# A change to a kernel

A Trainium2 kernel in raw Bass. Each change is traced through the code before it is run; then its result is given, and at the end why.

## The inputs

From the reference program:

~~~python
D_MODEL = 1024
BATCH = 1
SEQ = 1024
DEPTH = 2
CHUNK = 64
HEAD_DIM = 64
N_MIXERS = 2
SWA_Q_HEADS = 16
SWA_KV_HEADS = 4
SWA_WINDOW = 128
SWA_WIN_CHUNKS = SWA_WINDOW // CHUNK
FOX_HEADS = 16
FOX_QBLOCK = 128
D_FF = -(-8 * D_MODEL // (3 * 256)) * 256
ROPE_THETA = 10000.0
RMS_EPS = 1e-6
NEG_INF = -1e30
N_A_LAYERS = (DEPTH + 1) // 2
N_B_LAYERS = DEPTH // 2
kernel_name = "hybrid_swa_sink_fox_trunk"
_drawn_inputs = setup_inputs
def setup_inputs(seed: int = 0) -> dict:
    key = jax.random.key(seed)
    ks = jax.random.split(key, 16)
    f32 = jnp.float32
    D = D_MODEL
    swa_in_w = (SWA_Q_HEADS + 2 * SWA_KV_HEADS) * HEAD_DIM
    fox_in_w = 3 * FOX_HEADS * HEAD_DIM + FOX_HEADS
    x = jax.random.normal(ks[0], (BATCH, SEQ, D), f32)
    norm_mix = 1.0 + 0.05 * jax.random.normal(ks[1], (DEPTH, D), f32)
    norm_ffn = 1.0 + 0.05 * jax.random.normal(ks[2], (DEPTH, D), f32)
    swa_w_in = jax.random.normal(ks[3], (N_A_LAYERS, D, swa_in_w), f32) * D ** -0.5
    swa_sinks = jax.random.normal(ks[4], (N_A_LAYERS, SWA_Q_HEADS), f32)
    swa_w_out = jax.random.normal(ks[5], (N_A_LAYERS, SWA_Q_HEADS * HEAD_DIM, D), f32) * (SWA_Q_HEADS * HEAD_DIM) ** -0.5
    fox_w_in = jax.random.normal(ks[6], (N_B_LAYERS, D, fox_in_w), f32) * D ** -0.5
    fox_f_bias = (jnp.linspace(1.0, 6.0, FOX_HEADS, dtype=f32)[None, :]
                  + 0.1 * jax.random.normal(ks[7], (N_B_LAYERS, FOX_HEADS), f32))
    fox_w_out = jax.random.normal(ks[8], (N_B_LAYERS, FOX_HEADS * HEAD_DIM, D), f32) * (FOX_HEADS * HEAD_DIM) ** -0.5
    ffn_w_gate_up = jax.random.normal(ks[9], (DEPTH, D, 2 * D_FF), f32) * D ** -0.5
    ffn_w_down = jax.random.normal(ks[10], (DEPTH, D_FF, D), f32) * D_FF ** -0.5
    norm_final = 1.0 + 0.05 * jax.random.normal(ks[11], (D,), f32)
    return {"x": x, "norm_mix": norm_mix, "norm_ffn": norm_ffn,
            "swa_w_in": swa_w_in, "swa_sinks": swa_sinks, "swa_w_out": swa_w_out,
            "fox_w_in": fox_w_in, "fox_f_bias": fox_f_bias, "fox_w_out": fox_w_out,
            "ffn_w_gate_up": ffn_w_gate_up, "ffn_w_down": ffn_w_down,
            "norm_final": norm_final}
def setup_inputs(seed=0):
    import zlib
    import numpy as np
    out = dict(_drawn_inputs(seed))
    spreads = {}
    factors = {'swa_sinks': 8.0}
    for name, (base, spread) in spreads.items():
        noise = np.random.default_rng([zlib.crc32(name.encode()), seed]).standard_normal(out[name].shape)
        drawn = base * np.exp(spread * noise) if base else spread * noise
        out[name] = __import__('jax').numpy.asarray(drawn.astype(out[name].dtype))
    for name, factor in factors.items():
        out[name] = (out[name] * factor).astype(out[name].dtype)
    return out
~~~

## The kernel

This version passes the check below. Parts that the changes do not touch are left out, as marked.

~~~python
import numpy as np
from contextlib import ExitStack
import concourse.bass as bass
from concourse import mybir
FP32 = mybir.dt.float32
F32R = mybir.dt.float32r
BF16 = mybir.dt.bfloat16
ALU = mybir.AluOpType
ACT = mybir.ActivationFunctionType
AX = mybir.AxisListType
P = 128
SEQ = 1024
D = 1024
KD = D // P
TT = SEQ // P
HALF = SEQ // 2
# ... lines 17 to 19 left out
GQ = SWA_Q // SWA_KV
# ... lines 21 to 27 stand in the diff
FOX_IN = 3 * FOX_H * HD // P
# ... lines 29 to 31 left out
def trunk(nc, x, norm_mix, norm_ffn, swa_w_in, swa_sinks, swa_w_out, fox_w_in, fox_f_bias, fox_w_out,
          w_gate_up, w_down, norm_final, rope, masks, out):
    ctx = ExitStack()
    with ctx:
        base = (nc.sbuf_base + 63) // 64 * 64
        def at(name, kib, shape, dt=FP32):
            return nc.alloc_sbuf_tensor_at(name, shape, dt, offset=base + int(kib * 1024))
        x_t = at("x_t", 0, [P, KD, SEQ])
# ... lines 40 to 65 left out
        w_hi = [at(f"w_hi{i}", 104 + 4 * i, [P, KD, P], F32R) for i in range(2)]
        w_lo = [at(f"w_lo{i}", 112 + 4 * i, [P, KD, P], F32R) for i in range(2)]
# ... lines 68 to 77 left out
        hid_out = [at(f"hid_out{i}", 8 + 4 * i, [P, SEQ]) for i in range(2)]
        a_raw = [at(f"a_raw{i}", 32 + 8 * i, [P, 2, KD, P]) for i in range(2)]
        a_sum = [at(f"a_sum{i}", 48 + 2 * i, [P, KH, P]) for i in range(4)]
        a_hi = [at(f"a_hi{i}", 56 + 4 * i, [P, KH, P], F32R) for i in range(7)]
        a_lo = [at(f"a_lo{i}", 58 + 4 * i, [P, KH, P], F32R) for i in range(7)]
# ... lines 83 to 88 left out
        B_AT = (188, 172, 156, 140, 108, 132, 92)
        B_LO = (196, 180, 164, 148, 116, 124, 100)
        b_hi = [at(f"b_hi{i}", B_AT[i], [P, KH, HALF], F32R) for i in range(7)]
        b_lo = [at(f"b_lo{i}", B_LO[i], [P, KH, HALF], F32R) for i in range(7)]
        b_full = [None, None] + [at(f"b_full{i}", 100 if i == 2 else B_LO[i], [P, KH, HALF]) for i in range(2, 7)]
        n00, n10, n01 = [at(f"n{w}", k0, [P, KH, HALF]) for w, k0 in (("00", 124), ("10", 132), ("01", 92))]
        n11 = b_full[5]
# ... lines 96 to 104 stand in the diff
            t = nc.alloc_sbuf_tensor_at(name, shape, dt, offset=base + small_at[0], align_bytes=8)
# ... lines 106 to 133 left out
        psum = nc.alloc_psum_tensor("psum", [P, 8 * HALF], FP32)
        bank = [psum[:, i * HALF:(i + 1) * HALF] for i in range(8)]
        x_scr = nc.dram_tensor("x_scr", [P, KD, SEQ], FP32).ap()
# ... lines 137 to 142 stand in the diff
        w_loaded = [sem(f"w_loaded{i}") for i in range(2)]
        w_high = sem("w_high")
        w_split = sem("w_split")
        mm_done = sem("mm_done")
# ... lines 147 to 186 left out
        a_low = sem("a_low")
        prod_a = sem("prod_a")
        prod_b = sem("prod_b")
# ... lines 190 to 193 left out
        c_done = sem("c_done")
        silu_done = sem("silu_done")
        hid_done = sem("hid_done")
        hid_stored = [sem(f"hid_stored{i}") for i in range(2)]
        n_done = sem("n_done")
# ... lines 199 to 208 stand in the diff
        out_t = sem("out_t")
        out_ready = [sem(f"out_ready{i}") for i in range(2)]
        out_stored = [sem(f"out_stored{i}") for i in range(2)]
# ... lines 212 to 228 stand in the diff
            return bank[5] if k else start_ssq
# ... lines 230 to 236 left out
        def prod_at(r, i):
            return (prod_a, 2 * r + i + 1) if i < 2 else (prod_b, 5 * r + i - 1)
        def prod_bank(q, i):
            return bank[4 * q + P_BANK[i]]
        def a_block(q, i):
            if i in S_OF:
# ... lines 243 to 254 stand in the diff
        def half(h):
            return slice(h * HALF, (h + 1) * HALF)
# ... lines 257 to 373 left out
        dn_view = [w_down[i].rearrange("(k p) n -> p k n", p=P) for i in range(2)]
# ... lines 375 to 377 left out
        def _(sp):
            def load_w(c, p, src, n=KD, into=w_raw):
                wait(sp, w_split, c - 1)
                sp.dma_start(into[p][:, 0:n, :], src).then_inc(w_loaded[p], 16)
# ... lines 382 to 428 left out
            def load_a(layer, j, q):
                r = FT * layer + j
                wait(sp, a_low, NP * (r - 1))
                sp.dma_start(a_raw[q][:, 0, :, :], strip(gu_view[layer], j)).then_inc(a_loaded[q], 16)
                sp.dma_start(a_raw[q][:, 1, :, :], strip(gu_view[layer], FT + j)).then_inc(a_loaded[q], 16)
# ... lines 434 to 491 stand in the diff
                    sp.wait_ge(stored[0], 16 * FOX_H + 16)
                    sp.wait_ge(x_stored, 16 * (2 * KD + 1))
                    load_pair(a, 0, 0)
                sp.wait_ge(mm_done, 2 * (C_O1 if a.fox else C_O0))
# ... lines 496 to 568 left out
        def _(pool):
# ... lines 570 to 597 left out
            def weight_sums(r, q):
# ... lines 599 to 601 left out
                for n, (dst, in0, in1, op) in enumerate(((0, a10, a11, ALU.add), (1, a00, a10, ALU.subtract),
# ... lines 603 to 605 left out
                    wait(pool, a_summed, 4 * r + n)
                    nc.gpsimd.tensor_tensor(a_sum[dst][:, :, :], in0, in1, op).then_inc(a_summed, 1)
            def ffn_sums(layer):
                weight_sums(FT * layer + 1, 1)
# ... lines 610 to 615 stand in the diff
# ... lines 616 to 657 left out
# ... lines 658 to 668 stand in the diff
            def high(c, p):
                if isinstance(c, int) and c < SWA_IN:
                    act.wait_ge(w_scaled, c + 1)
                else:
                    act.wait_ge(w_loaded[p], 8 * (c - p) + 16)
                wait(act, mm_done, 2 * c - 2)
                nc.scalar.activation(w_hi[p][:, :, :], w_raw[p][:, :, :], ACT.Copy).then_inc(w_high, 1)
            def d_high(c, p):
                act.wait_ge(w_loaded[p], 8 * (c - p) + 16)
                wait(act, mm_done, 2 * c - 2)
                nc.scalar.activation(dw_hi[p][:, :, :], dw_raw[p][:, :, :], ACT.Copy).then_inc(w_high, 1)
            def norm_root(k, part=None):
                if k == 0:
                    act.wait_ge(start_sum, TT)
# ... lines 683 to 799 left out
            def update_ffn(c0, k, c_next=None):
                def pair(i, ahead):
                    for p in range(2):
                        c, m = c0 + 2 * i + p, 2 * i + p
                        for h in range(2):
                            act.wait_ge(evac_done, 2 * c + h + 1)
                            apart(act)
                            dst = (h_hi if c_next else x_fin)[:, bass.ds(m, 1), half(h)]
                            nc.scalar.activation(dst, x_t[:, bass.ds(m, 1), half(h)], ACT.Copy,
                                                 scale=gains[:, k + 1, bass.ds(m, 1)]).then_inc(hi_done, 1)
                            squares(m, k, h)
                        if c_next:
                            act.dma_start(x_scr[:, bass.ds(m, 1), :], x_t[:, bass.ds(m, 1), :]).then_inc(x_stored, 16)
                        if ahead:
                            d_high(c + 2, p)
                        elif c_next:
                            d_high(c_next + p, p)
                with act.Fori(0, KD // 2 - 1) as i:
                    pair(i, True)
                pair(KD // 2 - 1, False)
# ... lines 820 to 826 left out
            def block_high(layer, i):
                src = (n00, n10, b_full[2], b_full[3], b_full[4], n11, b_full[6])[i]
                if i < 2 or i == 5:
                    act.wait_ge(n_done, 4 * layer + (1, 2, 0, 0, 0, 4)[i])
# ... lines 831 to 843 stand in the diff
                wait(act, c_done, 4 * r - 3)
                nc.scalar.activation(p1_keep[:, :], bk(0), ACT.Copy).then_inc(p1_kept, 1)
# ... lines 846 to 851 left out
                wait(act, p57_kept, r)
                nc.scalar.activation(p5_keep[:, :], bk(2), ACT.Copy).then_inc(p5_kept, 1)
                if not last:
# ... lines 855 to 863 stand in the diff
                if not last:
# ... lines 865 to 879 stand in the diff
                for i in range(2):
                    weight_high(r0 + 1, 1, i)
# ... lines 882 to 886 left out
                with act.Fori(1, FT // 2 - 1) as i:
                    for q in range(2):
# ... lines 889 to 905 stand in the diff
                act.wait_ge(xin_t, t + 1)
                nc.scalar.activation(h_hi[here], ps, ACT.Copy)
                nc.scalar.activation(x_t[here], ps, ACT.Copy).then_inc(start_copy, 1)
# ... lines 909 to 923 left out
            act.wait_ge(x_stored, 16)
# ... lines 925 to 931 stand in the diff
            nc.scalar.activation(wf_hi, wf_raw[:, :, :], ACT.Copy).then_inc(gate_w, 1)
# ... lines 933 to 965 left out
            act.wait_ge(x_stored, 16 * (2 * KD + 1))
# ... lines 967 to 973 stand in the diff
                act.wait_ge(out_t, t + 1)
                nc.scalar.activation(out_tile[t][:, :], out_bank(t), ACT.Copy, scale=nat_y[:, t:t + 1])\
# ... lines 976 to 979 left out
        def _(dve):
            V = nc.vector
            def low(c, p):
                dve.wait_ge(w_high, c + 1)
                V.tensor_tensor(w_lo[p][:, :, :], w_raw[p][:, :, :], w_hi[p][:, :, :].bitcast(FP32), ALU.subtract)\
                    .then_inc(w_split, 1)
            def d_low(c, p):
                dve.wait_ge(w_high, c + 1)
                V.tensor_tensor(dw_lo[p][:, :, :], dw_raw[p][:, :, :], dw_hi[p][:, :, :].bitcast(FP32), ALU.subtract)\
                    .then_inc(w_split, 1)
            newton_at = [0]
            def step(ins):
# ... lines 992 to 1115 left out
            def add_strip(c, m, p):
                for h in range(2):
                    dve.wait_ge(mm_done, 2 * c + h + 1)
                    xs = x_t[:, bass.ds(m, 1), half(h)]
                    V.tensor_tensor(xs, bank[2 * p + h].unsqueeze(1), xs, ALU.add).then_inc(evac_done, 1)
# ... lines 1121 to 1144 left out
            def update_ffn(c0, c_next=None):
                def low_part(k):
                    for h in range(2):
                        dve.wait_ge(hi_done, 2 * k + h + 1)
                        V.scalar_tensor_tensor(out=h_lo[:, k, half(h)], in0=x_t[:, k, half(h)],
                                               scalar=gains[:, 2, k:k + 1], in1=h_hi[:, k, half(h)].bitcast(FP32),
                                               op0=ALU.mult, op1=ALU.subtract).then_inc(h_ready, 1)
                for m in range(KD):
                    add_strip(c0 + m, m, m % 2)
                    if m < KD - 2 or c_next:
                        d_low(c0 + m + 2, m % 2)
                    if c_next and m:
                        low_part(m - 1)
                if c_next:
                    low_part(KD - 1)
            def weight_low(r, q, i):
                dve.wait_ge(a_high, NP * r + i + 1)
# ... lines 1162 to 1174 left out
            def blocks_dve(layer, k):
                n0, t0 = 4 * layer, 4 * layer
# ... lines 1177 to 1189 left out
                dve.wait_ge(t_dve, t0 + 3)
                mixed(b_full[6], n10, b_full[4])
# ... lines 1192 to 1203 stand in the diff
                hid_h = [hid_out[q][:, half(h)] for h in range(2)]
# ... lines 1205 to 1216 left out
                wait(dve, c_done, 4 * r - 2)
                V.tensor_tensor(p57_keep[:, :], bk(3), p5_keep[:, :], ALU.add).then_inc(p57_kept, 1)
# ... lines 1219 to 1226 stand in the diff
                V.tensor_tensor(hid_h[1], u2_keep[:, :], p57_keep[:, :], ALU.add).then_inc(c_done, 1)
# ... lines 1228 to 1243 stand in the diff
                    weight_low(r + 1, 1 - q, 6)
# ... lines 1245 to 1251 stand in the diff
                for i in range(2):
                    weight_low(r0 + 1, 1, i)
                blocks_dve(layer, k)
# ... lines 1255 to 1278 stand in the diff
                dve.wait_ge(start_copy, t + 1)
                V.tensor_tensor(h_lo[here], start_ps(t), h_hi[here].bitcast(FP32), ALU.subtract).then_inc(h_ready, 1)
                wait(dve, start_sum, t)
# ... lines 1282 to 1325 left out
                        scores(swa, 0, 0, s)
# ... lines 1327 to 1333 stand in the diff
            V.memset(wf_both[:, :, FOX_H:2 * FOX_H].bitcast(FP32), 0.0).then_inc(gate_w, 1)
            V.tensor_tensor(wf_lo, wf_raw[:, :, :], wf_hi.bitcast(FP32), ALU.subtract).then_inc(gate_w, 1)
# ... lines 1336 to 1380 left out
            with dve.Fori(0, 4) as i:
                for p in range(2):
                    m = 2 * i + p
                    value_strip(C_A1 + 16 + m, p, SWA_V + m)
# ... lines 1385 to 1391 stand in the diff
                V.tensor_scalar(out_tile[t][:, :], out_bank(t), nat_y[:, t:t + 1], None, ALU.mult)\
                    .then_inc(out_ready[0], 1)
# ... lines 1394 to 1410 stand in the diff
                        after(h)
# ... lines 1412 to 1467 left out
            def linear_rest(c0, pairs, n, mh, ml, first=1, w=(w_hi, w_lo)):
                with pe.Fori(first, pairs) as i:
                    for p in range(2):
                        chunk(c0 + 2 * i + p, p, n, mh, ml, w=w)
# ... lines 1472 to 1621 left out
            def product(r, q, i, blocks=None):
# ... lines 1623 to 1632 left out
                for j in range(KH):
# ... lines 1634 to 1637 left out
                    last = T.matmul(out_ps, a_lo[i][:, j, :], b_hi[i][:, j, :], start=False, stop=j == KH - 1,
                                    skip_group_check=True)
# ... lines 1640 to 1644 left out
            def ffn(layer, c0, k):
                r0, b0 = FT * layer, NP * layer
# ... lines 1647 to 1655 left out
                for i in range(2, NP):
                    product(r0 + 1, 1, i)
# ... lines 1658 to 1672 stand in the diff
# ... lines 1673 to 1676 left out
                for k in range(KD):
                    at0 = t % 4 * D + k * P
# ... lines 1679 to 1744 left out
~~~

## The check

Each version is built for the chip and then run in the instruction-level simulator with its race detector on. The run must end, and the outputs must be finite and agree with the reference within bounds. A version can fail by a data race, a semaphore race, a deadlock, NaN or inf, wrong values, a read of memory that it has not written, or a refusal by the build. The simulator fills memory that was never written with NaN and refuses most reads of bytes that still belong to an earlier tile.

## Change 1, to the kernel above

~~~diff
--- before.py
+++ after.py
@@ -21,7 +21,10 @@
 FOX_H = 16
 D_FF = 2816
 FT = D_FF // P
-FF_GROUPS = (8, 6, 8)
+DG = 2
+DSTEPS = 7 * DG
+DP = 4 * DSTEPS
+D_REST = FT - KD * DG
 KH = KD // 2
 SWA_IN = (SWA_Q + 2 * SWA_KV) * HD // P
 SWA_V = SWA_KV * HD // P
@@ -96,9 +99,15 @@
         dw_raw = [at(f"dw_raw{i}", 180 + 4 * i, [P, KD, P]) for i in range(2)]
         dw_hi = [at(f"dw_hi{i}", 188 + 4 * i, [P, KD, P], F32R) for i in range(2)]
         dw_lo = [at(f"dw_lo{i}", 196 + 4 * i, [P, KD, P], F32R) for i in range(2)]
-        set_hi = [at("set_hi0", 116, [P, 8, SEQ], F32R), at("set_hi1", 68, [P, 6, SEQ], F32R)]
-        set_lo = [at("set_lo0", 148, [P, 8, SEQ], F32R), at("set_lo1", 92, [P, 6, SEQ], F32R)]
-        set_full = [at("set_full0", 148, [P, 8, SEQ]), at("set_full1", 92, [P, 6, SEQ])]
+        SET_AT = (124, 132, 116, 172, 140, 148)
+        set_hi = [at(f"set_hi{i}", k, [P, SEQ], F32R) for i, k in enumerate(SET_AT)]
+        set_lo = [at(f"set_lo{i}", k + 4, [P, SEQ], F32R) for i, k in enumerate(SET_AT)]
+        set_full = [at(f"set_full{i}", k + 4, [P, SEQ]) for i, k in enumerate(SET_AT)]
+        d_even = [at(f"d_even{w}", 32 + 4 * w, [P, KD, P]) for w in range(4)]
+        d_odd = [[at(f"d_odd{g}{w}", (108, 92)[g] + 4 * w, [P, KD, P]) for w in range(4)] for g in range(DG)]
+        d_diff = [at(f"d_diff{i}", 84 + 2 * i, [P, KH, P]) for i in range(2)]
+        d_full = [at(f"d_full{i}", B_LO[i], [P, KH, HALF]) for i in range(4)]
+        t_out = at("t_out", 16, [P, 4, HALF])
         small_at = [204 * 1024]
         def small(name, shape, dt=FP32):
             size = int(np.prod(shape[1:])) * (2 if dt == BF16 else 4)
@@ -137,6 +146,7 @@
         fox_qk = [nc.dram_tensor(f"fox_qk_{w}", [2 * FOX_H * HD, SEQ], FP32).ap() for w in ("hi", "lo")]
         fox_v = nc.dram_tensor("fox_v", [FOX_H // 2 * P, TT, P], FP32).ap()
         hid_scr = nc.dram_tensor("hid_scr", [P, FT, SEQ], FP32).ap()
+        t_scr = nc.dram_tensor("t_scr", [P, KH * DG, 4 * HALF], FP32).ap()
         cum_scr = nc.dram_tensor("cum_scr", [FOX_H, SEQ], FP32).ap()
         def sem(name):
             return ctx.enter_context(nc.semaphore(name))
@@ -199,10 +209,21 @@
         t_dve = sem("t_dve")
         b_high = sem("b_high")
         b_low = sem("b_low")
-        set0_in = [sem(f"set0_in{i}") for i in range(4)]
-        set_in = [sem(f"set_in{i}") for i in range(4)]
+        set_in = [sem(f"set_in{i}") for i in range(D_REST)]
         set_high = sem("set_high")
         set_low = sem("set_low")
+        t_made = sem("t_made")
+        t_stored = sem("t_stored")
+        d_even_in = [sem(f"d_even_in{w}") for w in range(4)]
+        d_odd_in = [sem(f"d_odd_in{g}") for g in range(DG)]
+        d_block_in = [sem(f"d_block_in{i}") for i in range(4)]
+        d_summed = sem("d_summed")
+        d_ahigh = sem("d_ahigh")
+        d_alow = sem("d_alow")
+        d_bhigh = sem("d_bhigh")
+        d_blow = sem("d_blow")
+        d_prod = sem("d_prod")
+        d_add = sem("d_add")
         x_ffn = [sem(f"x_ffn{i}") for i in range(4)]
         x_stored = sem("x_stored")
         x_back = [sem(f"x_back{i}") for i in range(4)]
@@ -212,17 +233,24 @@
         C_A0 = 0
         C_O0 = C_A0 + SWA_IN
         C_F0 = C_O0 + 2 * KD
-        C_A1 = C_F0 + KD * len(FF_GROUPS)
+        C_A1 = C_F0 + KD
         C_O1 = C_A1 + FOX_IN
         C_F1 = C_O1 + 2 * KD
-        C_END = C_F1 + KD * len(FF_GROUPS)
+        C_END = C_F1 + KD
         def wait(eng, s, value):
             if not (isinstance(value, int) and value <= 0):
                 eng.wait_ge(s, value)
         NP = 7
         P_BANK = (0, 2, 1, 3, 0, 1, 3)
         S_OF = {2: 0, 3: 1, 4: 2, 5: 3}
-        K_ORDER = (6, 7, 0, 1, 2, 3, 4, 5)
+        D_PAIRS = (3, 0, 1, 2)
+        D_SET_TICK = (33, 35, 37, 45, 51, 52)
+        D_W_TICK = (53, 54)
+        D_CHAIN = (0, 1, 0, 1, 1, 0, 1)
+        D_BEFORE = {2: 0, 3: 1, 4: 3, 5: 2, 6: 4}
+        D_TO = ((0, 0), (0, 0), (1, 1), (0, 1), (1, 1), (0, 1), (1, 0))
+        D_SUM = {2: 0, 3: 1, 4: 2, 5: 3}
+        D_SLOT = (0, 1, 2, 3, 0, 1, 2, 3, 0, 1, 2, 3, 0, 2)
         NORM_SEQ = {(0, None): 0, (1, 0): 1, (1, 1): 2, (2, None): 3, (3, 0): 4, (3, 1): 5, (4, None): 6}
         SQ_USED = (0, 14, 30, 44, 60)
         def norm_ssq(k):
@@ -243,12 +271,26 @@
                 return a_sum[S_OF[i]][:, :, :]
             strip, k0 = {0: (0, 0), 1: (0, KH), 6: (1, KH)}[i]
             return a_raw[q][:, strip, k0:k0 + KH, :]
-        def d_groups(c0):
-            t, found = 0, []
-            for gi, n in enumerate(FF_GROUPS):
-                found.append((gi, c0 + KD * gi, t, n))
-                t += n
-            return found
+        def d_split(c):
+            return c // 28, c % 28 // 4, c % 4
+        def d_bank(c):
+            g, i, w = d_split(c)
+            return bank[4 * D_CHAIN[i] + w]
+        def d_last_use(n):
+            return max((m for m in range(n) if D_SLOT[m] == D_SLOT[n]), default=None)
+        def d_loads(layer, n):
+            per_layer = len(range(n % 4, DSTEPS, 4))
+            return 16 * (per_layer * layer + n // 4 + 1)
+        def d_summed_at(layer, g, i, w):
+            return 16 * (DG * layer + g) + 4 * D_SUM[i] + w + 1
+        def k_half(tile, odd):
+            return tile[:, :, :].rearrange("p (k t) n -> p t k n", t=2)[:, odd]
+        def d_operand(g, i, w):
+            if i in (2, 3, 5):
+                return a_sum[w][:, :, :]
+            if i == 4:
+                return d_diff[w % 2][:, :, :]
+            return k_half(d_odd[g][w] if i == 6 else d_even[w], 0 if i == 1 else 1)
         def out_bank(t):
             b = (0, 2, 6)[t % 3]
             return psum[:, b * HALF:b * HALF + D]
@@ -434,58 +476,101 @@
             def store_hid(layer, j, q):
                 sp.wait_ge(hid_done, 2 * (FT * layer + j + 1))
                 sp.dma_start(hid_scr[:, bass.ds(j, 1), :], hid_out[q][:, :].unsqueeze(1)).then_inc(hid_stored[q], 16)
+            def store_t(layer, i):
+                sp.wait_ge(t_made, 4 * (KH * DG * layer + i + 1))
+                sp.dma_start(t_scr[:, bass.ds(i, 1), :], t_out[:, :, :].rearrange("p j n -> p (j n)").unsqueeze(1))\
+                    .then_inc(t_stored, 16)
             def load_ffn(layer, c0, stored_x):
                 load_a(layer, 2, 0)
                 load_a(layer, 3, 1)
                 store_hid(layer, 0, 0)
-                with sp.Fori(2, FT // 2) as i:
+                with sp.Fori(2, 2 + KH * DG) as i:
                     load_a(layer, 2 * i, 0)
                     store_hid(layer, 2 * i - 3, 1)
+                    store_t(layer, i - 2)
                     load_a(layer, 2 * i + 1, 1)
                     store_hid(layer, 2 * i - 2, 0)
+                load_a(layer, FT - 2, 0)
+                store_hid(layer, FT - 5, 1)
+                load_a(layer, FT - 1, 1)
+                store_hid(layer, FT - 4, 0)
                 store_hid(layer, FT - 3, 1)
-                store_hid(layer, FT - 2, 0)
-                last = FT * layer + FT - 1
-                view, n0 = dn_view[layer], FF_GROUPS[0]
-                def load_d(cd, m, t0, n):
-                    load_w(cd + m, m % 2, view[:, t0:t0 + n, m * P:(m + 1) * P], n, dw_raw)
+                load_down(layer, c0, stored_x)
+            def load_down(layer, c0, stored_x):
+                last, base = FT * layer + FT - 1, DP * layer
+                view = dn_view[layer]
+                hid_half = hid_scr.rearrange("p (k t) n -> p t k n", t=2)
+                def load_even(g, w):
+                    m = 2 * D_PAIRS[w]
+                    sp.dma_start(d_even[w][:, :, :], view[:, KD * g:KD * g + KD, m * P:(m + 1) * P]).then_inc(d_even_in[w], 16)
+                def load_odd(g, w):
+                    m = 2 * D_PAIRS[w] + 1
+                    sp.dma_start(d_odd[g][w][:, :, :], view[:, KD * g:KD * g + KD, m * P:(m + 1) * P]).then_inc(d_odd_in[g], 16)
+                def load_block(n):
+                    g, i = n // 7, n % 7
+                    ks = slice(KH * g, KH * g + KH)
+                    if i in (2, 3, 4, 6):
+                        j = {2: 0, 4: 1, 3: 2, 6: 3}[i]
+                        from_dram = t_scr[:, ks, j * HALF:(j + 1) * HALF]
+                    else:
+                        from_dram = hid_half[:, 0 if i == 1 else 1, ks, half(1 if i == 5 else 0)]
+                    if (m := d_last_use(n)) is None:
+                        sp.wait_ge(*prod_at(last, D_SLOT[n]))
+                    else:
+                        sp.wait_ge(d_prod, base + 4 * (m + 1))
+                    sp.dma_start(d_full[D_SLOT[n]][:, :, :], from_dram).then_inc(d_block_in[n % 4], 16)
+                def load_set(k):
+                    sp.dma_start(set_full[k][:, :], hid_scr[:, KD * DG + k, :]).then_inc(set_in[k], 16)
+                def load_d(m):
+                    load_w(c0 + m, m % 2, view[:, KD * DG:FT, m * P:(m + 1) * P], D_REST, dw_raw)
                 def load_x(i):
                     sp.dma_start(x_t[:, 2 * i:2 * i + 2, :], x_scr[:, 2 * i:2 * i + 2, :]).then_inc(x_ffn[i], 16)
-                def load_set(gi, i, t0):
-                    sp.dma_start(set_full[gi % 2][:, 2 * i:2 * i + 2, :], hid_scr[:, t0 + 2 * i:t0 + 2 * i + 2, :])\
-                        .then_inc((set_in if gi else set0_in)[i], 16)
-                sp.wait_ge(prod_a, 2 * (last + 1))
-                for q in range(2):
-                    sp.wait_ge(hid_stored[q], 16 * (FT // 2 * layer + 4))
-                load_set(0, 3, 0)
-                load_d(c0, 0, 0, n0)
-                sp.wait_ge(prod_b, 5 * last + 2)
-                load_set(0, 0, 0)
-                load_set(0, 1, 0)
-                load_set(0, 2, 0)
-                load_d(c0, 1, 0, n0)
+                sp.wait_ge(a_low, NP * last)
+                for w in range(2):
+                    load_even(0, w)
+                sp.wait_ge(x_stored, stored_x)
+                sp.wait_ge(t_stored, 16 * KH * DG * (layer + 1))
+                load_x(3)
+                store_hid(layer, FT - 2, 0)
+                sp.wait_ge(a_low, NP * (last + 1))
+                for w in range(2, 4):
+                    load_even(0, w)
+                load_x(2)
+                for n in range(4):
+                    load_block(n)
+                sp.wait_ge(*prod_at(last, 4))
+                for w in range(4):
+                    load_odd(0, w)
                 store_hid(layer, FT - 1, 1)
-                sp.wait_ge(x_stored, stored_x)
                 load_x(0)
-                load_d(c0, 2, 0, n0)
                 for q in range(2):
                     sp.wait_ge(hid_stored[q], 16 * (FT // 2 * (layer + 1)))
                 load_x(1)
-                load_d(c0, 3, 0, n0)
-                load_x(2)
-                load_x(3)
-                sp.wait_ge(prod_b, 5 * (last + 1))
-                for m in range(4, KD):
-                    load_d(c0, m, 0, n0)
-                    if m < 7:
-                        load_set(1, m - 4, n0)
-                for gi, cd, t0, n in d_groups(c0)[1:]:
-                    for m in range(KD):
-                        load_d(cd, m, t0, n)
-                        if gi == 1 and m % 2:
-                            if m == 1:
-                                sp.wait_ge(mm_done, 2 * cd)
-                            load_set(2, m // 2, t0 + n)
+                sp.wait_ge(*prod_at(last, 6))
+                for w in range(4):
+                    load_odd(1, w)
+                for n in range(4, DSTEPS):
+                    load_block(n)
+                    if n == 4:
+                        load_set(0)
+                        load_set(1)
+                    if n == 6:
+                        sp.wait_ge(d_summed, d_summed_at(layer, 0, 5, 3))
+                        for w in range(4):
+                            load_even(1, w)
+                    if n == 8:
+                        sp.wait_ge(d_alow, base + 28)
+                        load_set(2)
+                    if n == 12:
+                        sp.wait_ge(d_prod, base + 40)
+                        load_d(0)
+                        load_d(1)
+                        load_set(3)
+                sp.wait_ge(d_prod, base + 48)
+                load_set(4)
+                load_set(5)
+                for m in range(2, KD):
+                    load_d(m)
             def attention_loads(a):
                 if a.fox:
                     sp.wait_ge(gate_stored, 16)
@@ -610,6 +695,37 @@
                 with pool.Fori(1, FT // 2) as i:
                     for q in range(2):
                         weight_sums(FT * layer + 2 * i + q, q)
+            def down_sums(layer):
+                base, last = DP * layer, FT * layer + FT - 1
+                pool.wait_ge(a_low, NP * (last + 1))
+                for g in range(DG):
+                    for i in (2, 3, 4, 5):
+                        for w in range(4):
+                            even, odd = d_even[w], d_odd[g][w]
+                            before = base + 28 * g + w
+                            if i == 2:
+                                if w == 0:
+                                    pool.wait_ge(d_odd_in[g], 64 * (layer + 1))
+                                if g:
+                                    pool.wait_ge(d_alow, before - 28 + 4 * 5 + 1)
+                                dst, in0, in1, op = a_sum[w][:, :, :], k_half(odd, 0), k_half(odd, 1), ALU.add
+                            elif i == 3:
+                                pool.wait_ge(d_alow, before + 4 * 2 + 1)
+                                dst, in0, in1, op = a_sum[w][:, :, :], a_sum[w][:, :, :], k_half(even, 0), ALU.subtract
+                            elif i == 4:
+                                if w >= 2:
+                                    pool.wait_ge(d_alow, before + 4 * 4 - 1)
+                                elif g:
+                                    pool.wait_ge(d_alow, before - 28 + 4 * 4 + 3)
+                                else:
+                                    pool.wait_ge(c_done, 4 * (last + 1))
+                                dst, in0, in1, op = d_diff[w % 2][:, :, :], k_half(even, 0), k_half(odd, 0), ALU.subtract
+                            else:
+                                pool.wait_ge(d_alow, before + 4 * 3 + 1)
+                                dst, in0, in1, op = a_sum[w][:, :, :], k_half(even, 1), a_sum[w][:, :, :], ALU.subtract
+                            if i in (2, 3):
+                                pool.wait_ge(d_even_in[w], 16 * (DG * layer + g + 1))
+                            nc.gpsimd.tensor_tensor(dst, in0, in1, op).then_inc(d_summed, 1)
             def sum_squares_out(g):
                 used = SQ_USED[g]
                 for j in range(2 * KD):
@@ -658,11 +774,13 @@
             weight_sums(0, 0)
             sum_squares_out(0)
             ffn_sums(0)
+            down_sums(0)
             sum_squares(1)
             attention(fox)
             weight_sums(FT, 0)
             sum_squares_out(2)
             ffn_sums(1)
+            down_sums(1)
             sum_squares(3)
         @block.scalar
         def _(act):
@@ -831,13 +949,36 @@
                 if i >= 2:
                     act.wait_ge(t_dve, 4 * layer + (0, 0, 1, 2, 3, 4, 4)[i])
                 nc.scalar.activation(b_hi[i][:, :, :], src[:, :, :], ACT.Copy).then_inc(b_high, 1)
-            def set_high_of(dst, src):
-                nc.scalar.activation(dst, src, ACT.Copy).then_inc(set_high, 1)
-            def set0_high(layer, ks):
-                for k in ks:
-                    if k % 2 == 0:
-                        act.wait_ge(set0_in[k // 2], 16 * (layer + 1))
-                    set_high_of(set_hi[0][:, k, :], set_full[0][:, k, :])
+            def set_part_high(layer, k):
+                act.wait_ge(set_in[k], 16 * (layer + 1))
+                nc.scalar.activation(set_hi[k][:, :], set_full[k][:, :], ACT.Copy).then_inc(set_high, 1)
+            def down_weight_high(layer, c):
+                g, i, w = d_split(c)
+                if c >= NP:
+                    act.wait_ge(d_prod, DP * layer + c - NP + 1)
+                else:
+                    act.wait_ge(*prod_at(FT * layer + FT - 1, c))
+                if i in D_SUM:
+                    act.wait_ge(d_summed, d_summed_at(layer, g, i, w))
+                elif i == 6:
+                    act.wait_ge(d_odd_in[g], 64 * (layer + 1))
+                else:
+                    act.wait_ge(d_even_in[w], 16 * (DG * layer + g + 1))
+                nc.scalar.activation(a_hi[c % NP][:, :, :], d_operand(g, i, w), ACT.Copy).then_inc(d_ahigh, 1)
+            def down_block_high(layer, n):
+                act.wait_ge(d_block_in[n % 4], d_loads(layer, n))
+                nc.scalar.activation(b_hi[D_SLOT[n]][:, :, :], d_full[D_SLOT[n]][:, :, :], ACT.Copy).then_inc(d_bhigh, 1)
+            def down_act(layer, c0):
+                for c in range(DP):
+                    if c % 4 == 2 and c // 4 + 2 < DSTEPS:
+                        down_block_high(layer, c // 4 + 2)
+                    if c + NP < DP:
+                        down_weight_high(layer, c + NP)
+                    if c in D_SET_TICK:
+                        set_part_high(layer, D_SET_TICK.index(c))
+                    if c in D_W_TICK:
+                        act.wait_ge(d_prod, DP * layer + 4 * 13)
+                        d_high(c0 + D_W_TICK.index(c), D_W_TICK.index(c))
             def products_act(r, q, first=False, last=False, layer=0, c0=0):
                 bk = lambda i: prod_bank(q, i)
                 act.wait_ge(*prod_at(r, 0))
@@ -855,9 +996,10 @@
                     weight_high(r + 1, 1 - q, 2)
                     weight_high(r + 1, 1 - q, 3)
                 else:
-                    d_high(c0, 0)
-                    act.wait_ge(*prod_at(r, 3))
-                    set0_high(layer, (6, 7))
+                    down_weight_high(layer, 0)
+                    down_block_high(layer, 0)
+                    down_weight_high(layer, 1)
+                    down_weight_high(layer, 2)
                 act.wait_ge(*prod_at(r, 4))
                 wait(act, c_done, 4 * r)
                 nc.scalar.activation(u2_keep[:, :], bk(4), ACT.Copy).then_inc(u2_kept, 1)
@@ -865,15 +1007,16 @@
                     weight_high(r + 1, 1 - q, 4)
                     weight_high(r + 1, 1 - q, 5)
                 else:
-                    set0_high(layer, (0, 1))
+                    down_block_high(layer, 1)
+                    down_weight_high(layer, 3)
+                    down_weight_high(layer, 4)
                 act.wait_ge(c_done, 4 * r + 3)
                 nc.scalar.activation(gate_out[q][:, half(1)], gate_out[q][:, half(1)], ACT.Silu).then_inc(silu_done, 1)
                 if not last:
                     weight_high(r + 1, 1 - q, 6)
                 else:
-                    act.wait_ge(*prod_at(r, 5))
-                    set0_high(layer, (2, 3, 4, 5))
-                    d_high(c0 + 1, 1)
+                    down_weight_high(layer, 5)
+                    down_weight_high(layer, 6)
             def ffn(layer, c0, k):
                 r0 = FT * layer
                 norm_root(k, 1)
@@ -889,17 +1032,7 @@
                         products_act(r0 + 2 * i + q, q)
                 products_act(r0 + FT - 2, 0)
                 products_act(r0 + FT - 1, 1, False, True, layer, c0)
-                for m in range(KD):
-                    if m >= 2:
-                        if m % 2 == 0:
-                            act.wait_ge(set_in[m // 2 - 1], 16 * (2 * layer + 1))
-                        set_high_of(set_hi[1][:, m - 2, :], set_full[1][:, m - 2, :])
-                    d_high(c0 + m + 2, m % 2)
-                for m in range(KD):
-                    if m % 2 == 0:
-                        act.wait_ge(set_in[m // 2], 16 * ((2 * layer + 2) if m < 6 else layer + 1))
-                    set_high_of(set_hi[0][:, m, :], set_full[0][:, m, :])
-                    d_high(c0 + KD + m + 2, m % 2)
+                down_act(layer, c0)
             act.dma_start(gains[:, 0:1, :], norm_mix[0:1].rearrange("a (k p) -> p a k", p=P), allow_slow_non_contiguous=True).then_inc(gain_in, 16)
             for t in range(TT):
                 ps, here = start_ps(t), (slice(None), slice(None), slice(t * P, (t + 1) * P))
@@ -925,7 +1058,7 @@
             attention(swa)
             update_out(C_O0, 0, 0)
             ffn(0, C_F0, 1)
-            update_ffn(C_F0 + 2 * KD, 1, C_A1)
+            update_ffn(C_F0, 1, C_A1)
             norm_root(2)
             norm_spread(2)
             act.wait_ge(gate_in, 32)
@@ -967,7 +1100,7 @@
             attention(fox)
             update_out(C_O1, 2, 1)
             ffn(1, C_F1, 3)
-            update_ffn(C_F1 + 2 * KD, 3)
+            update_ffn(C_F1, 3)
             norm_root(4)
             act.wait_ge(newton, NEWTON_STEPS * 7)
             for t in range(1, TT, 2):
@@ -1192,12 +1325,50 @@
                 block_low(layer, 4, b_full[4])
                 block_low(layer, 5, n11)
                 block_low(layer, 6, b_full[6])
-            def set_low_of(dst, src, high_part):
-                V.tensor_tensor(dst, src, high_part.bitcast(FP32), ALU.subtract).then_inc(set_low, 1)
-            def set0_low(layer, at0, ks):
-                for n, k in enumerate(ks):
-                    dve.wait_ge(set_high, FT * layer + at0 + n + 1)
-                    set_low_of(set_lo[0][:, k, :], set_full[0][:, k, :], set_hi[0][:, k, :])
+            def set_part_low(layer, k):
+                dve.wait_ge(set_high, D_REST * layer + k + 1)
+                V.tensor_tensor(set_lo[k][:, :], set_full[k][:, :], set_hi[k][:, :].bitcast(FP32), ALU.subtract)\
+                    .then_inc(set_low, 1)
+            def hidden_mixed(layer, r, i):
+                n, (even, odd) = 4 * (KH * DG * layer + i), hid_out
+                dve.wait_ge(hid_done, 2 * (r + 1))
+                wait(dve, t_stored, 16 * (KH * DG * layer + i))
+                V.tensor_tensor(t_out[:, 0, :], even[:, half(1)], even[:, half(0)], ALU.subtract).then_inc(t_made, 1)
+                V.tensor_tensor(t_out[:, 1, :], odd[:, half(1)], even[:, half(1)], ALU.subtract).then_inc(t_made, 1)
+                dve.wait_ge(t_made, n + 1)
+                V.tensor_tensor(t_out[:, 2, :], odd[:, half(1)], t_out[:, 0, :], ALU.subtract).then_inc(t_made, 1)
+                dve.wait_ge(t_made, n + 3)
+                V.tensor_tensor(t_out[:, 3, :], odd[:, half(0)], t_out[:, 2, :], ALU.subtract).then_inc(t_made, 1)
+                dve.wait_ge(t_made, n + 4)
+            def down_weight_low(layer, c):
+                g, i, w = d_split(c)
+                dve.wait_ge(d_ahigh, DP * layer + c + 1)
+                V.tensor_tensor(a_lo[c % NP][:, :, :], d_operand(g, i, w), a_hi[c % NP][:, :, :].bitcast(FP32), ALU.subtract)\
+                    .then_inc(d_alow, 1)
+            def down_block_low(layer, n):
+                at0 = D_SLOT[n]
+                dve.wait_ge(d_bhigh, DSTEPS * layer + n + 1)
+                V.tensor_tensor(b_lo[at0][:, :, :], d_full[at0][:, :, :], b_hi[at0][:, :, :].bitcast(FP32), ALU.subtract)\
+                    .then_inc(d_blow, 1)
+            def down_dve(layer, c0):
+                base = DP * layer
+                for c in range(DP):
+                    g, i, w = d_split(c)
+                    row, h = D_TO[i]
+                    m = 2 * D_PAIRS[w] + row
+                    if c < 4:
+                        dve.wait_ge(x_ffn[D_PAIRS[w]], 16 * (layer + 1))
+                    dve.wait_ge(d_prod, base + c + 1)
+                    wait(dve, d_add, base + c - 3)
+                    V.tensor_tensor(x_t[:, m, half(h)], d_bank(c), x_t[:, m, half(h)], ALU.add).then_inc(d_add, 1)
+                    if c % 4 == 2 and c // 4 + 2 < DSTEPS:
+                        down_block_low(layer, c // 4 + 2)
+                    if c + NP < DP:
+                        down_weight_low(layer, c + NP)
+                    if c in D_SET_TICK:
+                        set_part_low(layer, D_SET_TICK.index(c))
+                    if c in D_W_TICK:
+                        d_low(c0 + D_W_TICK.index(c), D_W_TICK.index(c))
             def products_dve(r, j, q, first=False, last=False, layer=0, c0=0):
                 bk = lambda i: prod_bank(q, i)
                 gate_h = [gate_out[q][:, half(h)] for h in range(2)]
@@ -1219,8 +1390,10 @@
                 if not last:
                     weight_low(r + 1, 1 - q, 3)
                 else:
-                    d_low(c0, 0)
-                    set0_low(layer, 0, (6, 7))
+                    down_weight_low(layer, 0)
+                    down_block_low(layer, 0)
+                    down_weight_low(layer, 1)
+                    down_weight_low(layer, 2)
                 dve.wait_ge(u2_kept, r + 1)
                 dve.wait_ge(p57_kept, r + 1)
                 wait(dve, hid_stored[q], 8 * (r - q))
@@ -1228,16 +1401,19 @@
                 if not last:
                     weight_low(r + 1, 1 - q, 4)
                 else:
-                    set0_low(layer, 2, (0, 1))
+                    down_block_low(layer, 1)
+                    down_weight_low(layer, 3)
                 dve.wait_ge(*prod_at(r, 5))
                 V.tensor_tensor(gate_h[1], bk(5), u2_keep[:, :], ALU.add).then_inc(c_done, 1)
                 if not last:
                     weight_low(r + 1, 1 - q, 5)
+                else:
+                    down_weight_low(layer, 4)
                 dve.wait_ge(silu_done, 2 * r + 2)
                 dve.wait_ge(c_done, 4 * r + 3)
                 V.tensor_tensor(hid_h[1], hid_h[1], gate_h[1], ALU.mult).then_inc(hid_done, 1)
                 if last:
-                    set0_low(layer, 4, (2, 3, 4, 5))
+                    down_weight_low(layer, 5)
                 dve.wait_ge(*prod_at(r, 6))
                 V.tensor_tensor(hid_h[0], bk(6), u2_keep[:, :], ALU.add).then_inc(c_done, 1)
                 if not last:
@@ -1245,7 +1421,7 @@
                 dve.wait_ge(c_done, 4 * r + 4)
                 V.tensor_tensor(hid_h[0], hid_h[0], gate_h[0], ALU.mult).then_inc(hid_done, 1)
                 if last:
-                    d_low(c0 + 1, 1)
+                    down_weight_low(layer, 6)
             def ffn(layer, c0, k, stored_x):
                 r0 = FT * layer
                 norm_diag(k, 1)
@@ -1255,24 +1431,17 @@
                 dve.wait_ge(x_stored, stored_x)
                 products_dve(r0, 0, 0, True)
                 products_dve(r0 + 1, 1, 1)
-                with dve.Fori(1, FT // 2 - 1) as i:
+                hidden_mixed(layer, r0 + 1, 0)
+                with dve.Fori(1, KH * DG) as i:
+                    for q in range(2):
+                        products_dve(r0 + 2 * i + q, 2 * i + q, q)
+                    hidden_mixed(layer, r0 + 2 * i + 1, i)
+                with dve.Fori(KH * DG, FT // 2 - 1) as i:
                     for q in range(2):
                         products_dve(r0 + 2 * i + q, 2 * i + q, q)
                 products_dve(r0 + FT - 2, FT - 2, 0)
                 products_dve(r0 + FT - 1, FT - 1, 1, False, True, layer, c0)
-                done = FF_GROUPS[0]
-                for gi in range(2):
-                    behind = 2 if gi == 0 else 0
-                    for m in range(KD):
-                        if gi == 0 and m % 2 == 0:
-                            dve.wait_ge(x_ffn[m // 2], 16 * (layer + 1))
-                        if m >= behind:
-                            dve.wait_ge(set_high, FT * layer + done + m - behind + 1)
-                            at0 = (slice(None), m - behind, slice(None))
-                            set_low_of(set_lo[1 - gi][at0], set_full[1 - gi][at0], set_hi[1 - gi][at0])
-                        add_strip(c0 + KD * gi + m, m, m % 2)
-                        d_low(c0 + KD * gi + m + 2, m % 2)
-                    done += FF_GROUPS[gi + 1]
+                down_dve(layer, c0)
             V.memset(eps_c[:, :], EPS)
             for t in range(TT):
                 here = (slice(None), slice(None), slice(t * P, (t + 1) * P))
@@ -1327,7 +1496,7 @@
             attention(swa)
             update_out(C_O0, 0, 0, 1)
             ffn(0, C_F0, 1, 16 * (KD + 1))
-            update_ffn(C_F0 + 2 * KD, C_A1)
+            update_ffn(C_F0, C_A1)
             norm_diag(2)
             dve.wait_ge(rstd_ready, 6)
             dve.wait_ge(gate_w, 1)
@@ -1385,7 +1554,7 @@
             attention(fox)
             update_out(C_O1, 1, 2, 3)
             ffn(1, C_F1, 3, 16 * (3 * KD + 1))
-            update_ffn(C_F1 + 2 * KD)
+            update_ffn(C_F1)
             norm_factor(4)
             for t in range(0, TT, 2):
                 dve.wait_ge(out_t, t + 1)
@@ -1394,17 +1563,19 @@
         @block.tensor
         def _(pe):
             T = nc.tensor
-            def chunk(c, p, n, mh, ml, ready=None, after=None, w=(w_hi, w_lo), order=None):
+            def columns(m, k, h):
+                return m[k][:, half(h)] if isinstance(m, list) else m[:, k, half(h)]
+            def chunk(c, p, n, mh, ml, ready=None, after=None, w=(w_hi, w_lo)):
                 whi, wlo = w[0][p], w[1][p]
                 pe.wait_ge(w_split, c + 1)
                 for h in range(2):
                     wait(pe, evac_done, 2 * c + h - 3)
-                    for i, k in enumerate(order or range(n)):
+                    for i, k in enumerate(range(n)):
                         if ready:
                             ready(h, i)
-                        T.matmul(bank[2 * p + h], whi[:, k, :], mh[:, k, half(h)], start=i == 0, stop=False)
-                        T.matmul(bank[2 * p + h], whi[:, k, :], ml[:, k, half(h)], start=False, stop=False)
-                        last = T.matmul(bank[2 * p + h], wlo[:, k, :], mh[:, k, half(h)], start=False,
+                        T.matmul(bank[2 * p + h], whi[:, k, :], columns(mh, k, h), start=i == 0, stop=False)
+                        T.matmul(bank[2 * p + h], whi[:, k, :], columns(ml, k, h), start=False, stop=False)
+                        last = T.matmul(bank[2 * p + h], wlo[:, k, :], columns(mh, k, h), start=False,
                                         stop=i == n - 1)
                     last.then_inc(mm_done, 1)
                     if after:
@@ -1658,15 +1829,36 @@
                 with pe.Fori(1, FT // 2) as i:
                     for q in range(2):
                         products(r0 + 2 * i + q, q)
-                pe.wait_ge(c_done, 4 * (r0 + FT - 1))
-                t0 = FT * layer
-                for gi, cd, t, n in d_groups(c0):
-                    def set_wait(h, i, t=t, gi=gi, n=n):
-                        pe.wait_ge(set_low, t0 + t + (i + 1 if gi == 0 else n))
-                    mh, ml = set_hi[gi % 2], set_lo[gi % 2]
-                    chunk(cd, 0, n, mh, ml, set_wait, w=(dw_hi, dw_lo), order=None if gi else K_ORDER)
-                    chunk(cd + 1, 1, n, mh, ml, w=(dw_hi, dw_lo))
-                    linear_rest(cd, KD // 2, n, mh, ml, w=(dw_hi, dw_lo))
+                down_products(layer)
+                def set_wait(h, k):
+                    pe.wait_ge(set_low, D_REST * layer + k + 1)
+                pe.wait_ge(d_add, DP * layer + 52)
+                chunk(c0, 0, D_REST, set_hi, set_lo, set_wait, w=(dw_hi, dw_lo))
+                chunk(c0 + 1, 1, D_REST, set_hi, set_lo, w=(dw_hi, dw_lo))
+                linear_rest(c0, KD // 2, D_REST, set_hi, set_lo, w=(dw_hi, dw_lo))
+            def down_products(layer):
+                base, last = DP * layer, FT * layer + FT - 1
+                for c in range(DP):
+                    g, i, w = d_split(c)
+                    n = 7 * g + i
+                    if w == 0:
+                        pe.wait_ge(d_blow, DSTEPS * layer + n + 1)
+                    pe.wait_ge(d_alow, base + c + 1)
+                    if i in D_BEFORE:
+                        pe.wait_ge(d_add, base + 28 * g + 4 * D_BEFORE[i] + w + 1)
+                    elif g:
+                        pe.wait_ge(d_add, base + 28 * (g - 1) + 4 * (5 + i) + w + 1)
+                    elif w == 0:
+                        pe.wait_ge(c_done, 4 * (last + i))
+                    at0, begin = D_SLOT[n], i < 3
+                    for j in range(KH):
+                        T.matmul(d_bank(c), a_hi[c % NP][:, j, :], b_hi[at0][:, j, :], start=begin and j == 0, stop=False,
+                                 skip_group_check=True)
+                        T.matmul(d_bank(c), a_hi[c % NP][:, j, :], b_lo[at0][:, j, :], start=False, stop=False,
+                                 skip_group_check=True)
+                        p_last = T.matmul(d_bank(c), a_lo[c % NP][:, j, :], b_hi[at0][:, j, :], start=False, stop=j == KH - 1,
+                                          skip_group_check=True)
+                    p_last.then_inc(d_prod, 1)
             pe.wait_ge(ident_in, 16)
             pe.wait_ge(ones_ready, 1)
             for t in range(TT):
~~~

### Trace

1. Hunks in order.
- Constants: DG=2, DSTEPS=14, DP=56, D_REST=6.
- Buffers: six one-strip sets; `d_even` at 32..48 KiB, `d_odd` at 108..124 and 92..108, `d_diff` at 84..88, `d_full` on B_LO[0..3], `t_out` at 16..24. DRAM gains `t_scr`.
- New semaphores. C_A1 and C_END shrink to one group of eight chunks.
- SP: `store_t`, `load_down`. Pool: `down_sums`.
- ACT: `down_weight_high`, `down_block_high`, `set_part_high`.
- DVE: `hidden_mixed`, `down_dve`.
- PE: `columns`, `down_products`, a chunk pass over the remaining six tiles.

2. Does the algebra give the product? Let A00 and A01 be the `k_half` 0 and 1 of even strips, A10 and A11 those of odd strips. `t_out` holds T1=B01-B00, T3=B11-B01, T2=B11-T1 and B10-T2.
- The products are i=0 A01·B10, i=1 A00·B00, i=2 (A10+A11)·T1, i=3 S2·T2, i=4 (A00-A10)·T3, i=5 (A01-S2)·B11, i=6 A11·(B10-T2).
- The `load_block` map {2:0,4:1,3:2,6:3} picks the matching T. Chain 0 holds i=0, then restarts as P5, then P5+P3. Chain 1 holds P1, U2, U3, U3+P4'.
- D_TO gives C00=P2+P1, C11=P5+U3, C01=U2+(P5+P3), C10=U3+P4'. These are the Winograd sums with correct signs.

3. PSUM. `begin = i < 3` starts i=0, 1, 2; later steps add onto set bits. D_BEFORE makes i=2,3,4,5,6 wait for the add of 0,1,3,2,4 with the same w. Group 1 waits for the adds of i=5 and i=6. At g=0, i=0 waits `c_done` 4·last (banks 0..3, row q=0) and i=1 waits 4·(last+1) (banks 4..7). Chunks use banks 0..3 after `d_add` 52, and the last chain-0 add is c=51. No bank is shared early.

4. `hidden_mixed`. It runs after row 2i+1 and waits `hid_done` 2(r+1), so both hid_out buffers hold rows 2i and 2i+1. It reads t_out[0] after n+1 and t_out[2] after n+3, and waits n+4 before row 2i+2 can rewrite hid_out[0]. The trips are i=0, 1..7, then rows 16..19, then 20 and 21. SP at i=2 stores t 0, and at i=9 stores t 7. Then come load 20, store 17, load 21, stores 18 and 19. Could `store_t(i-2)` block a load DVE needs? It needs rows up to 2i-3 and the lows of row 2i-2, whose loads came a trip earlier. No cycle.

5. The removed `hid_stored` wait before block loads. Does anything order hid_scr rows 0..15 before `load_block`? `store_hid(FT-2)` waits `hid_done` of row 20. Before writing rows 19 and 20, DVE waited `hid_stored[q]` for 8(r-q), which covers rows through 17 and 18. t_scr is covered by `sp.wait_ge(t_stored, 16 * KH * DG * (layer + 1))`. Sets wait for all stores.

6. Last-row interleave. ACT runs weight 0, block 0, weights 1 and 2, waits for product 4, then block 1, weights 3 and 4, then `c_done` 4r+3. DVE lags in matching order. Product 4 needs only the earlier p1 evacuation; products 5 and 6 need p5 and p57, both done before the new work. Block n<4 waits for `prod_at(last, n)`, which frees that slot. `load_odd(0)` waits for product 4 (108..124), `load_odd(1)` for product 6 (92..108). This closes without a deadlock.

7. Middle ticks. Block n is split at tick 4(n-2)+2. SP loads n=4,5,6 after d_prod 4, 8, 12. It then waits `d_summed` 16, which needs the low of c=17 for `d_diff[1]`, produced at tick 10. That tick needs block 4, already loaded. Block 7 loads after d_prod 16 and is needed at tick 22. At n=8, `d_alow` 28 comes at tick 20, which needs block 6 at tick 18, loaded. At n=12, d_prod 40 needs blocks through 9. Block 13 needs 44 and is used at tick 46. SP never waits on a block it has not issued.

8. Pool. a_sum[w] is overwritten at i=3 after low 8+w, at i=5 after low 12+w, and at the next i=2 after low 20+w. `d_diff` at w≥2 waits for the low of w-2; group 1 at w=0 waits base+19, the low of c=18. Pool read-after-write on a_sum runs through d_summed, ACT and DVE. `load_even(1)` follows d_prod 12 and d_summed 16, so every reader of even group 0 is finished.

9. Set and weight placement. Sets 0 and 1 (124..140) follow product 6. Set 2 (116..124) follows `d_alow` 28, the last reader of odd group 0. Set 3 (172..180) and dw_raw (180..188) follow d_prod 40, the end of n=9 on slot 1. Sets 4 and 5 follow d_prod 48, the end of n=11 on slot 3. dw_hi is written after d_prod 52, the end of n=12 on slot 0. `d_block_in` counts are 4,4,3,3 per layer, as `d_loads` computes, and each earlier waiter is past before reuse.

10. `load_d` now fills only dw_raw[:, 0:6], yet `d_high` reads all eight. Are slices 6 and 7 unwritten? At 183..184 and 187..188 KiB they hold finite `b_lo[1]` data from block 9, ordered through d_prod 40. The matmuls use only k<6. The bytes are neither NaN nor racing. A check that tracks overlapping fixed-address tensors by name would object; these are not pool tiles.

11. Same-engine reads of x_t. Adds to one target are at least four apart and `wait(dve, d_add, base + c - 3)` covers distance four. Add 53 writes strip 1, half 0. `add_strip` for m=1 waits on mm_done of chunk c0+1, which needs the w_split of `d_low` at tick 54, later on the FIFO DVE. Strips 7, 3 and 5 close likewise through later splits.

12. x_t reload. x(2) follows t_stored; x(0) and x(1) follow the final hid work. x(3), at 24..32, now loads before the last row ends. The addresses of gate_out and the keep buffers are left out, so their absence from 16..32 and the 84..88 overlay cannot be fully seen. `c_done` 4(last+1) before d_diff fits keep buffers there.

13. Chunk counts. C_F0=28, C_A1=36 and C_F1=76 are even, so `8 * (c - p) + 16` still matches; w_split and evac_done advance eight per layer.

14. Weighing. No printed line yields a certain failure. The riskiest new access is the stale quarter of dw_raw, closed for ordering by `sp.wait_ge(d_prod, base + 40)`. Next are the left-out buffer addresses. The forecast is a pass.

Verdict before the run: it passes the check (chance of passing: 77 in 100).

### Result

The version read memory that it had not written, or went out of bounds.

~~~text
RuntimeError: Attempt to read data for sbuf tensor dw_raw0_199 (id: 156) accessed memory that's potentially conflicting with
  - b_lo1_185 (line 41, 
~~~

## Trying a fix

Step 10 of the trace found this access. `load_d` fills `dw_raw[:, 0:6]`, `d_high` reads eight slices, and slices 6 and 7 of `dw_raw0` at 183..184 KiB still belong to `b_lo1` (180..188). The repair bounds the FFN splits, while `c_next` keeps eight.

~~~diff
--- before.py
+++ after.py
@@ -792,8 +792,8 @@
                 wait(act, mm_done, 2 * c - 2)
                 nc.scalar.activation(w_hi[p][:, :, :], w_raw[p][:, :, :], ACT.Copy).then_inc(w_high, 1)
-            def d_high(c, p):
+            def d_high(c, p, n=KD):
                 act.wait_ge(w_loaded[p], 8 * (c - p) + 16)
                 wait(act, mm_done, 2 * c - 2)
-                nc.scalar.activation(dw_hi[p][:, :, :], dw_raw[p][:, :, :], ACT.Copy).then_inc(w_high, 1)
+                nc.scalar.activation(dw_hi[p][:, 0:n, :], dw_raw[p][:, 0:n, :], ACT.Copy).then_inc(w_high, 1)
             def norm_root(k, part=None):
                 if k == 0:
@@ -930,5 +930,5 @@
                             act.dma_start(x_scr[:, bass.ds(m, 1), :], x_t[:, bass.ds(m, 1), :]).then_inc(x_stored, 16)
                         if ahead:
-                            d_high(c + 2, p)
+                            d_high(c + 2, p, D_REST)
                         elif c_next:
                             d_high(c_next + p, p)
@@ -979,5 +979,5 @@
                     if c in D_W_TICK:
                         act.wait_ge(d_prod, DP * layer + 4 * 13)
-                        d_high(c0 + D_W_TICK.index(c), D_W_TICK.index(c))
+                        d_high(c0 + D_W_TICK.index(c), D_W_TICK.index(c), D_REST)
             def products_act(r, q, first=False, last=False, layer=0, c0=0):
                 bk = lambda i: prod_bank(q, i)
@@ -1117,7 +1117,7 @@
                 V.tensor_tensor(w_lo[p][:, :, :], w_raw[p][:, :, :], w_hi[p][:, :, :].bitcast(FP32), ALU.subtract)\
                     .then_inc(w_split, 1)
-            def d_low(c, p):
+            def d_low(c, p, n=KD):
                 dve.wait_ge(w_high, c + 1)
-                V.tensor_tensor(dw_lo[p][:, :, :], dw_raw[p][:, :, :], dw_hi[p][:, :, :].bitcast(FP32), ALU.subtract)\
+                V.tensor_tensor(dw_lo[p][:, 0:n, :], dw_raw[p][:, 0:n, :], dw_hi[p][:, 0:n, :].bitcast(FP32), ALU.subtract)\
                     .then_inc(w_split, 1)
             newton_at = [0]
@@ -1286,5 +1286,5 @@
                     add_strip(c0 + m, m, m % 2)
                     if m < KD - 2 or c_next:
-                        d_low(c0 + m + 2, m % 2)
+                        d_low(c0 + m + 2, m % 2, D_REST if m < KD - 2 else KD)
                     if c_next and m:
                         low_part(m - 1)
@@ -1369,5 +1369,5 @@
                         set_part_low(layer, D_SET_TICK.index(c))
                     if c in D_W_TICK:
-                        d_low(c0 + D_W_TICK.index(c), D_W_TICK.index(c))
+                        d_low(c0 + D_W_TICK.index(c), D_W_TICK.index(c), D_REST)
             def products_dve(r, j, q, first=False, last=False, layer=0, c0=0):
                 bk = lambda i: prod_bank(q, i)
~~~

Both splits of the remaining six tiles now read and write only slices 0..5, which are all the PE chunks use. Calls for `c_next` keep eight slices, since the next projection has KD tiles; that its left-out load fills all eight is likely, not printed. Semaphore counts and addresses stay as they were. The remaining risk is a later fault that the stop hid, such as a reload over a buffer whose address is left out. A pass is the likelier outcome. Chance of passing: 85 in 100.

The patched version passed the check.

The run confirms that bounding both splits satisfies the check with every other line of the change kept; the patched version was not run on a chip. The patch cures the fault for the check, adds no wait and gives up no overlap. The bounds in `d_high` and in `d_low` were not run apart, so neither is proven alone. That the `c_next` load fills all eight slices was a guess at left-out lines. Only six tiles of weights remain to be loaded; filling slices 6 and 7 in some other way was not run.

## Why change 1 failed

The deciding rule is the check's own: it refuses most reads of bytes that still belong to an earlier tile. A DMA of six slices takes over only those six.

The passing kernel also read eight slices after six-slice loads. There `FF_GROUPS` began with 8, so each FFN's first loads filled both whole buffers before the group of 6.

By the code a chip is not harmed by this fault (not run): `chunk` multiplies only k < 6, and `d_prod` 40 and 52 order the reuse of these bytes.

On a chip. Only the checker objects to this; by the code and the pages no harm to the result on a chip follows (not run).

The trace in hindsight. Step 10 found the place and the right bytes, then closed it wrongly: "A check that tracks overlapping fixed-address tensors by name would object; these are not pool tiles." It assumed that ownership is followed only for pool tiles. The stated check has no such exception, and the run shows it applied to tensors made with `alloc_sbuf_tensor_at`.

That the data is finite and ordered answers the NaN and race questions, not ownership.

Step 14 repeated the error by saying that no printed line gives a certain failure. It called the quarter "closed for ordering" by `sp.wait_ge(d_prod, base + 40)`, which is true, but that wait does not write slices 6 and 7, so the forecast of a pass did not follow. The recounted numbers in steps 5, 7, 8 and 11 hold. Step 13 miscounts one semaphore: `add_strip` increments `evac_done` once per half, so it advances by sixteen over the eight chunks, and only `w_split` advances by eight. The waits on `evac_done` use 2 * c, so the slip hides no fault.

To carry over. When a change makes the first load into an overlaid buffer shorter, compare the slices loaded with the slices every later instruction reads. Under this check, a semaphore wait or an unused result does not excuse reading bytes another tensor wrote last.
